# A change to a kernel

A Trainium2 kernel in Tile. Each change is traced through the code before it is run; then its result is given, and at the end why.

## The inputs

From the reference program:

~~~python
D_MODEL = 2048
BATCH = 1
SEQ = 256
DEPTH = 1
DEC_BATCH = 8
DEC_SEQ = 4
PAST_LEN = 2048
PAGE_SIZE = 128
HEAD_DIM = 64
D_RWKV = D_MODEL // 2
N_HEADS = D_RWKV // HEAD_DIM
RANK_W = 64
RANK_A = 64
RANK_G = 160
D_SHIFT = 3 * D_RWKV + RANK_W + RANK_A + RANK_G
D_POOL = D_MODEL // 2
POOL_WINDOWS = (2, 4, 8, 16)
N_POOL_GROUPS = len(POOL_WINDOWS)
POOL_GROUP = D_POOL // N_POOL_GROUPS
POOL_HIST = max(POOL_WINDOWS) - 1
D_IN = D_SHIFT + D_POOL + 2 * D_MODEL
D_FF = 5632
CONV_W = 3
NORM_EPS = 1e-6
GN_EPS = 64e-5
kernel_name = 'rwkv7_pool_gated_hybrid_step'
_first_inputs = setup_inputs
_narrow_inputs = setup_inputs
~~~

The reference program's inputs, by name, type and shape:

~~~text
x_prompt: float32 [1, 256, 2048]
x_sample: float32 [8, 4, 2048]
state_shift: float32 [1, 8, 1, 3360]
state_wkv: float32 [1, 8, 16, 64, 64]
state_pool: float32 [1, 8, 15, 1024]
state_conv: float32 [1, 8, 2, 5632]
norm_pre_mix: float32 [1, 2048]
w_in: float32 [1, 2048, 8480]
mu_shift: float32 [1, 3360]
w0: float32 [1, 1024]
w2: float32 [1, 64, 1024]
a0: float32 [1, 1024]
a2: float32 [1, 64, 1024]
g2: float32 [1, 160, 1024]
k_k: float32 [1, 1024]
k_a: float32 [1, 1024]
r_k: float32 [1, 16, 64]
lnx_w: float32 [1, 1024]
lnx_b: float32 [1, 1024]
w_branch_a: float32 [1, 1024, 2048]
pool_w: float32 [1, 4, 256, 256]
pool_scale: float32 [1, 1024]
w_branch_b: float32 [1, 1024, 2048]
w_out: float32 [1, 2048, 2048]
norm_post_mix: float32 [1, 2048]
norm_pre_ffn: float32 [1, 2048]
w_ffn_in: float32 [1, 2048, 11264]
conv_w: float32 [1, 3, 5632]
conv_b: float32 [1, 5632]
w_ffn_out: float32 [1, 5632, 2048]
norm_post_ffn: float32 [1, 2048]
~~~

## The kernel

This version passes the check below. Parts that the changes do not touch are left out, as marked.

~~~python
import math
from contextlib import ExitStack
import numpy as np
import concourse.bass as bass
import concourse.tile as tile
from concourse import mybir
from concourse._compat import with_exitstack
F32 = mybir.dt.float32
F32R = mybir.dt.float32r
AF = mybir.ActivationFunctionType
ALU = mybir.AluOpType
AX = mybir.AxisListType
PSUM = bass.MemoryType.PSUM
DRAM = bass.MemoryType.DRAM
P = 128
D = 2048
KD = D // P
TP = 256
NB = 8
NS = 4
N = TP + NB * NS
DR = 1024
DP = 1024
DFF = 5632
NF = DFF // P
C = 64
# ... lines 27 to 40 stand in the diff
    ("g1", 16), ("mu", NZ), ("w0", 8), ("a0", 8), ("kk", 8), ("ka", 8), ("rk", 8), ("lw", 8), ("lb", 8),
    ("psc", 8), ("g2", 16), ("g3", 16), ("cw0", NF), ("cw1", NF), ("cw2", NF), ("cb", NF), ("g4", 16),
):
    VEC[_n] = _o
    _o += _w
NVEC = _o
CON = {}
# ... lines 48 to 54 stand in the diff
NCON = _o
def constants():
    c = np.zeros((P, NCON), np.float32)
    def put(name, a):
        o, w = CON[name]
        c[:, o:o + w] = a
# ... lines 61 to 66 left out
    t = np.arange(64)[None, :]
    put("gmask", np.concatenate([i < t, i <= t], axis=1))
    s = (p % 32)[:, None]
    u = np.arange(32)[None, :]
    b = s % 8 == u % 8
# ... lines 72 to 79 stand in the diff
    return c
@with_exitstack
def hybrid_step(ctx: ExitStack, tc: tile.TileContext, t):
    nc = tc.nc
    act, dve, pool, pe = nc.scalar, nc.vector, nc.gpsimd, nc.tensor
    cst = ctx.enter_context(tc.tile_pool(name="cst", bufs=1))
    wp = ctx.enter_context(tc.tile_pool(name="wp", bufs=3))
    xp = ctx.enter_context(tc.tile_pool(name="xp", bufs=1))
    psa = ctx.enter_context(tc.tile_pool(name="psa", bufs=3, space=PSUM))
    psb = ctx.enter_context(tc.tile_pool(name="psb", bufs=3, space=PSUM))
    psg = ctx.enter_context(tc.tile_pool(name="psg", bufs=2, space=PSUM))
    drm = ctx.enter_context(tc.tile_pool(name="drm", bufs=2, space=DRAM))
    dmb = ctx.enter_context(tc.tile_pool(name="dmb", bufs=1, space=DRAM))
    units = []
    def add_units(ap, nk):
        first = len(units)
        for k0 in range(0, nk, UK):
            units.append((ap[:, k0:min(k0 + UK, nk), :], min(UK, nk - k0)))
        return list(range(first, len(units)))
    def add_together(aps):
        us = [[] for _ in aps]
        for k0 in range(0, KD, 4):
            for a, u in zip(aps, us):
                u.append(len(units))
# ... lines 104 to 124 stand in the diff
    for f0, nf in THIRDS:
        ins = []
        if f0 == 0:
            u = add_together([wf[0], wf[NF], wf[1], wf[NF + 1]])
            ins = [(u[0], u[1]), (u[2], u[3])]
        ins += [(add_units(wf[f], KD), add_units(wf[NF + f], KD)) for f in range(f0 + len(ins), f0 + nf)]
        outs = [add_units(t["w_ffn_out"][j][:, f0:f0 + nf, :], nf) for j in range(16)]
        seq_ffn.append((ins, outs))
    raw, parts = {}, {}
    cursor = {"load": 0, "split": 0}
    def load_to(u):
        while cursor["load"] <= min(u, len(units) - 1):
# ... lines 137 to 143 stand in the diff
    def split_to(u):
        while cursor["split"] <= min(u, len(units) - 1):
            i = cursor["split"]
            load_to(i)
# ... lines 148 to 155 stand in the diff
            cursor["split"] += 1
    side, waits, later = [], [0], []
    def defer(fn, slots=1):
        later.append([slots, fn])
    def advance():
        for e in later:
            e[0] -= 1
        while later and later[0][0] <= 0:
            later.pop(0)[1]()
        if waits[0] > 0:
            waits[0] -= 1
            return
        while side:
            try:
                n = next(side[0])
                waits[0] = (n or 1) - 1
                return
            except StopIteration:
                side.pop(0)
    def drain_later():
        while later:
            later.pop(0)[1]()
    def drain_side():
        drain_later()
        while side:
            for _ in side.pop(0):
                pass
        waits[0] = 0
    def three(ps, hi, lo, xh, xl, start, stop):
# ... lines 185 to 194 stand in the diff
            if j % 4 == 3 or j == nk - 1:
                advance()
        return k + nk
    def dense(us, xh, xl):
        ps = psa.tile([P, 512], F32, tag="acc", name="acc")
        n = sum(units[u][1] for u in us)
        k = 0
        for u in us:
            k = dense_unit(ps, u, xh, xl, k, n)
        return ps
    def dense_together(uss, xh, xl, pools):
        pss = [p.tile([P, 512], F32, tag=tag, name="acc") for p, tag in pools]
        for c in range(len(uss[0])):
            for ps, us in zip(pss, uss):
                dense_unit(ps, us[c], xh, xl, 4 * c, KD)
        return pss
    vec = cst.tile([P, NVEC], F32, name="vec")
    con = cst.tile([P, NCON], F32, name="con")
    xe = ExitStack()
    xr_p = xe.enter_context(tc.tile_pool(name="xr", bufs=1, side="right"))
    nc.scalar.dma_start(out=vec, in_=t["vec"])
    xr = []
    for q in range(4):
# ... lines 218 to 223 left out
        load_to(min(q + 2, 3))
    nc.scalar.dma_start(out=con, in_=t["con"])
    def v_(name, i, n=1):
        return vec[:, VEC[name] + i:VEC[name] + i + n]
    def c_(name):
# ... lines 229 to 252 stand in the diff
    acc = cst.tile([P, N], F32, tag="acc1", name="acc1")
    xh, xl = [None] * KD, [None] * KD
    def first_parts(k):
        xh[k], xl[k] = scaled_parts(k, xr[k], v_("g1", k))
    def first_squares(k):
# ... lines 258 to 260 left out
        sq = xr_p.tile([P, N], F32, tag="sq", name="sq", bufs=3)
# ... lines 262 to 265 left out
        dve.tensor_tensor(acc, acc, sq, op=ALU.add)
    def startup():
        for k in range(KD):
# ... lines 269 to 271 left out
            if k > 3 and k % 2:
                yield
    for k in range(2):
        first_parts(k)
    split_to(0)
    for k in range(2, 4):
# ... lines 278 to 338 stand in the diff
    sh_out = zp_.tile([P, NZ, 1 + NB], F32, name="sh_out")
    der = zp_.tile([P, 4, 8], F32, name="der")
    dve.tensor_scalar(der[:, 0], v_("w0", 0, 8), 0.5, None, op0=ALU.mult)
    dve.tensor_scalar(der[:, 1], v_("a0", 0, 8), 0.5, None, op0=ALU.mult)
    dve.tensor_scalar(der[:, 2], v_("ka", 0, 8), 0.5, None, op0=ALU.mult)
# ... lines 344 to 346 left out
    def shift_mix(z, ps, m, out, then=None):
        zt = zp_.tile([P, ZE], F32, tag="zt", name="zt", bufs=2)
        df = zp_.tile([P, N], F32, tag="df", name="df", bufs=2)
        pool.memset(zt[:m, 0:1], 0.0)
        pool.tensor_copy(zt[:m, ZB:ZB + NB], sh_st[:m, z, :])
        dve.tensor_tensor(zt[:m, 1:ZB], ps[:m, :TP], rst1[:m, :TP], op=ALU.mult)
        dve.tensor_tensor(zt[:m, ZB + NB:], ps[:m, TP:N], rst1[:m, TP:], op=ALU.mult)
        pool.tensor_tensor(df[:m, :TP], zt[:m, 0:TP], zt[:m, 1:ZB], op=ALU.subtract)
        pool.tensor_tensor(df[:m, TP:], zt[:m, ZB:ZE - NB], zt[:m, ZB + NB:], op=ALU.subtract)
        pool.tensor_copy(sh_out[:m, z, 0:1], zt[:m, ZB - 1:ZB])
        pool.tensor_copy(sh_out[:m, z, 1:], zt[:m, ZE - NB:])
        def mix():
            mu = vec[:m, VEC["mu"] + z:VEC["mu"] + z + 1]
            dve.scalar_tensor_tensor(out[:m, :TP], df[:m, :TP], mu, zt[:m, 1:ZB], op0=ALU.mult, op1=ALU.add)
            dve.scalar_tensor_tensor(out[:m, TP:], df[:m, TP:], mu, zt[:m, ZB + NB:], op0=ALU.mult, op1=ALU.add)
            if then:
                then()
        defer(mix, 1)
    ga_p = ye.enter_context(tc.tile_pool(name="gap", bufs=3))
    zwa, zg0, zg1 = (ga_p.tile([P, N], F32, tag="th", name=n) for n in ("zwa", "zg0", "zg1"))
    zg1 = zg1[0:96]
    zwa_h, zwa_l, zg0_h, zg0_l = (zp_.tile([P, N], F32R, name=n) for n in ("zwa_h", "zwa_l", "zg0_h", "zg0_l"))
    zg1_s = zp_.tile([96, N], F32R, name="zg1_s")
    def then_wa():
        act.activation(out=zwa[0:64], in_=zwa[0:64], func=AF.Tanh)
        exact_parts(zwa_h, zwa_l, zwa)
    def then_g(z):
        act.activation(out=z, in_=z, func=AF.Tanh, scale=0.5)
        dve.tensor_scalar(z, z, 0.5, 0.5, op0=ALU.mult, op1=ALU.add)
    def then_g0():
        then_g(zg0)
        exact_parts(zg0_h, zg0_l, zg0)
    def then_g1():
# ... lines 380 to 408 stand in the diff
    G = 2
    W2 = [P, G, N]
    NC2 = NCH * G
    HALF = (slice(0, 64), slice(64, 128))
    VR = (slice(0, 32), slice(96, 128))
    UR = (slice(32, 64), slice(64, 96))
# ... lines 415 to 443 stand in the diff
        for i in range(G):
            m = p0 + i
            for dst, h, row in ((thw, HALF[0], 0), (tha, HALF[1], 1)):
                ps = psb.tile([P, 512], F32, tag="s", name="ps_w")
                ms = slice(i * P, (i + 1) * P)
                three(ps[:, :N], lo_h[h, ms], lo_l[h, ms], zwa_h[h], zwa_l[h], True, True)
                act.activation(out=dst[:, i], in_=ps[:, :N], func=AF.Tanh, scale=0.5, bias=der[:, row, m:m + 1])
        ps = psb.tile([P, NC2 + G, 2], F32, tag="s", name="ps_n")
# ... lines 452 to 468 left out
        cum = kp.tile(W2, F32, tag="t3", name="cum")
        for i in range(G):
            dve.tensor_tensor_scan(cum[:, i, :TP], c_("scan"), ld[:, i, :TP], 0.0, op0=ALU.mult, op1=ALU.add)
# ... lines 472 to 489 left out
        pool.tensor_tensor(kq, kq, kx, op=ALU.mult)
# ... lines 491 to 498 left out
        KB = kp.tile([P, NCH, G, 2, C], F32, tag="KB", name="KB")
        KBs = kp.tile([P, G, 2, 32], F32, tag="KBs", name="KBs")
        rh = kp.tile(W2, F32R, tag="t0", name="rh")
        rl = kp.tile(W2, F32R, tag="t3", name="rl")
        for i in range(G):
            dve.scalar_tensor_tensor(rr[:, i], rr[:, i], v_("rk", p0 + i), kq[:, i], op0=ALU.mult, op1=ALU.mult)
        for eng, src, flip in ((dve, kq, 0), (pool, bb, 1)):
# ... lines 506 to 513 left out
        for src, flip in ((kq, 0), (bb, 1)):
# ... lines 515 to 545 left out
        dA = drm.tile([32, 32, 32], F32, tag="dA", name="dA")
        dW = drm.tile([32, 32, 32], F32, tag="dW", name="dW")
# ... lines 548 to 567 left out
        ps = psb.tile([P, 512], F32, tag="s", name="ps_v")
# ... lines 569 to 573 left out
        for par in range(2):
            act.copy(out=UV[HALF[par], :, par, :], in_=ps[HALF[par]].rearrange("p (a v) -> p a v", v=C))
        psv = psb.tile([P, G, C], F32, tag="s", name="ps_sv")
        for i, par in heads:
            h = HALF[par]
            pe.matmul(psv[VR[par], i], vv[h, i, TP:], ident[h, h], start=True, stop=True, tile_position=(h.start, VR[par].start))
# ... lines 580 to 588 stand in the diff
        psq = psb.tile([P, G, 2, 32], F32, tag="s", name="ps_sg")
        for i, par in heads:
            h = HALF[par]
            pe.matmul(psq[h, i], KBs[h, i].rearrange("p s t -> p (s t)"), AR[h, :, i, TP:], start=True, stop=True)
# ... lines 593 to 607 left out
        act.copy(out=BKs, in_=psk)
# ... lines 609 to 619 left out
        for i in range(G):
            pool.tensor_tensor(
                S0[:, i], S0[:, i], eP[:, i, N - NB:].unsqueeze(2).to_broadcast([P, NB, C]), op=ALU.mult
# ... lines 623 to 645 stand in the diff
        psx = psb.tile([P, G, C], F32, tag="s", name="ps_sx2")
        for i, par in heads:
# ... lines 648 to 659 left out
        for s in range(NS - 1):
            psl = psb.tile([P, G, C], F32, tag="s", name="ps_sl")
            src = UVs if s else Xs
# ... lines 663 to 680 left out
        uxs = kp.tile([P, G, NB, C], F32, tag="KB", name="ux")
# ... lines 682 to 688 left out
        for _ in inv:
            yield
        yield 2
        def sample_state(i):
            pst = psb.tile([P, NB, C], F32, tag="s", name="ps_st")
            for par in range(2):
                h = HALF[par]
# ... lines 696 to 701 stand in the diff
            for blk in range(2):
                q = par * 16 + blk * 8
                nc.sync.dma_start(
                    out=W[arow(par, blk), :, 32 * blk:32 * blk + 32], in_=dW[q:q + 8].rearrange("q i t -> i q t")
# ... lines 706 to 715 left out
        ps = psb.tile([P, 512], F32, tag="s", name="ps_q")
# ... lines 717 to 727 left out
        ps = psb.tile([P, 512], F32, tag="s", name="ps_w12")
# ... lines 729 to 750 left out
            X = kp.tile([P, G, C], F32, tag="X", name="X", bufs=2)
# ... lines 752 to 793 left out
        dve.tensor_tensor(Yt, Yt, st.to_broadcast([P, NY, C]), op=ALU.subtract)
        q2 = kp.tile([P, NY, C], F32, tag="t0", name="q2")
# ... lines 796 to 800 left out
        dve.tensor_tensor(Yt, Yt, st.to_broadcast([P, NY, C]), op=ALU.mult)
        yield 2
        Yc = kp.tile(W2, F32, tag="t1", name="Yc")
        for i in range(G):
# ... lines 805 to 813 left out
            dve.scalar_tensor_tensor(Yc[:, i], ps[:, :N], v_("lw", m), bv[:, i], op0=ALU.mult, op1=ALU.add)
        yield
        for i in range(G):
            m = p0 + i
            ms = slice(i * P, (i + 1) * P)
# ... lines 819 to 888 stand in the diff
        xq = ep.tile([P, 4, N], F32, tag=f"x2{q}", name=f"x2{q}")
        pool.dma_start(out=xq, in_=t["xT"][:, 4 * q:4 * q + 4, :])
        x2 += [xq[:, i] for i in range(4)]
    def square(src, name="sq"):
        sq = ep.tile([P, N], F32, tag="sq", name=name, bufs=3)
# ... lines 894 to 897 left out
    acc2 = ep.tile([P, N], F32, tag="accn", name="acc2")
    for j in range(16):
        ps = dense(seq_out[j], mh, ml)
        o = ep.tile([P, N], F32, tag=f"f{j}", name=f"og{j}")
        if j == 0:
            act.activation(out=acc2, in_=ps[:, :N], func=AF.Square)
        else:
            sq = square(ps[:, :N])
            if j < 15:
# ... lines 907 to 913 stand in the diff
        dve.tensor_tensor(og[k], og[k], rst2, op=ALU.mult)
        (dve if k % 4 == 0 else pool).tensor_tensor(x2[k], x2[k], og[k], op=ALU.add)
        xh[k], xl[k] = scaled_parts(k, x2[k], v_("g3", k))
    def second_squares(k):
        if k == 0:
            act.activation(out=acc3, in_=x2[0], func=AF.Square)
        else:
            sq = square(x2[k])
# ... lines 922 to 966 left out
        act.copy(out=h, in_=cv)
# ... lines 968 to 970 left out
    acc4 = ep.tile([P, N], F32, tag="accn", name="acc4")
    for third, (f0, nf) in enumerate(THIRDS):
        ins, outs = seq_ffn[third]
        ahl = []
        for fi in range(nf):
            if third == 0 and fi < 2:
                if fi == 0:
# ... lines 978 to 984 stand in the diff
                ahl.append(up_part(cv, pss[2 * fi + 1]))
            else:
                cv = gate_part(f0 + fi, dense(ins[fi][0], xh, xl))
                ahl.append(up_part(cv, dense(ins[fi][1], xh, xl)))
        ah, al = [a[0] for a in ahl], [a[1] for a in ahl]
        drain_later()
        if third == len(THIRDS) - 1:
            act.activation(out=warm, in_=c_("eps"), func=AF.Sqrt)
        for j in range(16):
# ... lines 994 to 999 left out
            if third == len(THIRDS) - 1:
                if j == 0:
                    act.activation(out=acc4, in_=f_sb[j], func=AF.Square)
                else:
                    sq = square(f_sb[j])
# ... lines 1005 to 1011 stand in the diff
        nc.sync.dma_start(out=t["o_y"][:, j, :], in_=f_sb[j])
_OUTS = {
    "o_y": (P, KD, N),
# ... lines 1015 to 1029 left out
def layout(inputs):
# ... lines 1031 to 1038 left out
    for g in range(4):
        for z in range(3):
            cols.append(r(z * DR + g * 256, z * DR + (g + 1) * 256))
    cols.append(r(DSH + DP, DSH + DP + D))
    out["w_in"] = _tiles(w, np.concatenate(cols))
    out["w_g1"] = np.tile(w[:, 3 * DR + 256:DSH].reshape(KD, P, 32), (1, 1, 3)).transpose(1, 0, 2)
    pw = i["pool_w"][0].reshape(4, 2, P, 2, P)
# ... lines 1046 to 1051 stand in the diff
    v = np.zeros((P, NVEC), np.float32)
    def put(name, a):
        n = -(-a.shape[-1] // P)
        b = np.zeros(n * P, np.float32)
        b[:a.shape[-1]] = a
        v[:, VEC[name]:VEC[name] + n] = b.reshape(n, P).T
# ... lines 1058 to 1060 left out
    for name, src in (("w0", "w0"), ("a0", "a0"), ("kk", "k_k"), ("ka", "k_a"), ("lw", "lnx_w"), ("lb", "lnx_b"),
                      ("psc", "pool_scale"), ("g2", "norm_post_mix"), ("g3", "norm_pre_ffn"), ("cb", "conv_b"),
                      ("g4", "norm_post_ffn")):
# ... lines 1064 to 1069 left out
    sh = np.zeros((NB, NZ * P), np.float32)
# ... lines 1071 to 1081 left out
def results(o):
    y = _rows(o["o_y"])
    y_p = y[None, :TP]
    y_s = y[TP:].reshape(NS, NB, D).transpose(1, 0, 2)
    sh = _rows(o["o_shift"])[:, :DSH]
    pw = o["o_pwkv"].reshape(2, C, 8, C).transpose(2, 0, 3, 1).reshape(1, 1, 16, C, C)
    sw = o["o_swkv"].reshape(2, C, 8, NB, C).transpose(3, 2, 0, 4, 1).reshape(1, NB, 16, C, C)
    pp = _rows(o["o_ppool"])[None, None]
# ... lines 1090 to 1094 left out
    return tuple(np.ascontiguousarray(a) for a in got)
# ... lines 1096 to 1110 left out
~~~

## The check

Each version is built for the chip and then run in the instruction-level simulator with its race detector on. The run must end, and the outputs must be finite and agree with the reference within bounds. A version can fail by a data race, a semaphore race, a deadlock, NaN or inf, wrong values, a read of memory that it has not written, or a refusal by the build. The simulator fills memory that was never written with NaN and refuses most reads of bytes that still belong to an earlier tile. Tile gives a tile its slot at its first write; tiles of one tag take their slots in the order in which the code first writes them, while other ready work may be reordered; a deadlock over slots is found when the kernel is built.

## Change 1, to the kernel above

~~~diff
--- before.py
+++ after.py
@@ -27,14 +27,19 @@
 NCH = TP // C
 DSH = 3 * DR + 64 + 64 + 160
 NZ = 27
+PORDER = (6, 7, 4, 5, 2, 3, 0, 1)
 WINS = (2, 4, 8, 16)
 HIST = 15
 EPS = 1e-6
 GN_EPS = 64e-5
 DCY = -0.5 * math.exp(-0.5)
-ORDER = (("rkv", 3), ("gate", 4), ("rkv", 1), ("gate", 12))
+UK = 4
+NSP = 8
+KA = 6
+ORDER = (
+    ("rkv", 1), ("pool", 1), ("b", 16), ("rkv", 1), ("rkv", 1), ("gate", 14), ("rkv", 1), ("gate", 2), ("ga", NSP - 1),
+)
 THIRDS = ((0, 16), (16, 16), (32, 12))
-UK = 8
 VEC = {}
 _o = 0
 for _n, _w in (
@@ -48,7 +53,7 @@
 _o = 0
 for _n, _w in (
     ("ident", 128), ("ones", 128), ("bones", 128), ("gmask", 128), ("smask", 64), ("bmask", 8),
-    ("scan", TP), ("inv0", 256), ("icnt", 16), ("eps", 1), ("gneps", 1),
+    ("scan", TP), ("inv0", 256), ("id8", 64), ("icnt", 16), ("eps", 1), ("gneps", 1),
 ):
     CON[_n] = (_o, _w)
     _o += _w
@@ -72,8 +77,9 @@
     put("smask", np.concatenate([b & (s < u), b & (s <= u)], axis=1))
     put("bmask", (p % 8)[:, None] == np.arange(8)[None, :])
     put("scan", (np.arange(TP) % C != 0)[None, :])
-    rows = 8 * (p // 32)[:, None, None] + np.arange(8)[None, :, None]
+    rows = 8 * (p % 4)[:, None, None] + np.arange(8)[None, :, None]
     put("inv0", (rows == np.arange(32)[None, None, :]).reshape(P, 256))
+    put("id8", np.eye(8).reshape(1, 64))
     put("icnt", (1.0 / (np.arange(16) + 1.0))[None, :])
     put("eps", EPS)
     put("gneps", GN_EPS)
@@ -104,21 +110,34 @@
                 units.append((a[:, k0:k0 + 4, :], 4))
         return us
     w_in = t["w_in"]
-    seq_pool = add_together([w_in[m] for m in range(3)]) + [add_units(w_in[m], KD) for m in range(3, 8)]
-    seq_lo = [add_units(w_in[24], KD), add_units(w_in[25], KD), add_units(t["w_g1"], KD)]
-    seq_pw = add_units(t["pool_w"], 16)
-    seq_rkv, seq_zgb, seq_bb = [], [], []
+    seq_lo = add_together([w_in[24], w_in[25], t["w_g1"]])
+    seq_pool, seq_pw, seq_rkv, seq_zgb, seq_bb, seq_zga = {}, {}, [], [], [], []
     for kind, n in ORDER:
         for _ in range(n):
             if kind == "rkv":
                 m = 26 + len(seq_rkv)
                 seq_rkv += [add_units(w_in[m + i], KD) for i in range(6)]
+            elif kind == "pool":
+                for q, m in enumerate(PORDER):
+                    seq_pool[m] = add_units(w_in[m], KD)
+                    if q % 2 == 0 and q:
+                        seq_pw[PORDER[q - 1] // 2] = add_units(t["pool_w"][:, 4 * (PORDER[q - 1] // 2):][:, :4], 4)
+                seq_zga.append(add_units(w_in[50], KD))
+                seq_pw[PORDER[-1] // 2] = add_units(t["pool_w"][:, 4 * (PORDER[-1] // 2):][:, :4], 4)
+            elif kind == "b":
+                seq_bb.append(add_units(t["w_branch_b"][len(seq_bb)], 8))
+            elif kind == "gate":
+                seq_zgb.append(add_units(w_in[8 + len(seq_zgb)], KD))
             else:
-                j = len(seq_zgb)
-                seq_zgb.append(add_units(w_in[8 + j], KD))
-                seq_bb.append(add_units(t["w_branch_b"][j], 8))
-    seq_zga = [add_units(w_in[50 + j], KD) for j in range(16)]
-    seq_ba = [add_units(t["w_branch_a"][j], 8) for j in range(16)]
+                seq_zga.append(add_units(w_in[50 + len(seq_zga)], KD))
+    seq_pa = [add_units(t["w_branch_a"][j][:, :KA], KA) for j in range(16)]
+    seq_ra = []
+    for j in range(NSP, 16):
+        seq_zga.append(add_units(w_in[50 + j], KD))
+        if j % 2:
+            seq_ra.append(add_units(t["w_branch_ar"][:, 2 * j - 2:2 * j + 2], 4)[0])
+    for j in range(0, NSP, 2):
+        seq_ra.append(add_units(t["w_branch_ar"][:, 2 * j:2 * j + 4], 4)[0])
     seq_out = [add_units(t["w_out"][j], KD) for j in range(16)]
     wf = t["w_ffn_in"]
     seq_ffn = []
@@ -137,7 +156,7 @@
             i = cursor["load"]
             ap, nk = units[i]
             m = ap.shape[2]
-            w = wp.tile([P, UK, P], F32, tag="raw", name="raw", bufs=4)
+            w = wp.tile([P, UK, P], F32, tag="raw", name="raw", bufs=7)
             nc.sync.dma_start(out=w[:, :nk, :m], in_=ap)
             raw[i] = w
             cursor["load"] += 1
@@ -148,8 +167,8 @@
             ap, nk = units[i]
             m = ap.shape[2]
             w = raw.pop(i)
-            hi = wp.tile([P, UK, P], F32R, tag="whi", name="whi")
-            lo = wp.tile([P, UK, P], F32R, tag="wlo", name="wlo")
+            hi = wp.tile([P, UK, P], F32R, tag="whi", name="whi", bufs=4)
+            lo = wp.tile([P, UK, P], F32R, tag="wlo", name="wlo", bufs=4)
             act.copy(out=hi[:, :nk, :m], in_=w[:, :nk, :m])
             dve.tensor_tensor(lo[:, :nk, :m], w[:, :nk, :m], hi[:, :nk, :m].bitcast(F32), op=ALU.subtract)
             parts[i] = (hi, lo)
@@ -185,10 +204,12 @@
         pe.matmul(ps, hi, xh, start=start, stop=False)
         pe.matmul(ps, hi, xl, start=False, stop=False)
         pe.matmul(ps, lo, xh, start=False, stop=stop)
+    def take(u):
+        split_to(u + 3)
+        load_to(u + 9)
+        return parts.pop(u)
     def dense_unit(ps, u, xh, xl, k, n):
-        split_to(u + 2)
-        load_to(u + 6)
-        hi, lo = parts.pop(u)
+        hi, lo = take(u)
         m, nk = units[u][0].shape[2], units[u][1]
         for j in range(nk):
             three(ps[:m, :N], hi[:, j, :m], lo[:, j, :m], xh[k + j], xl[k + j], k + j == 0, k + j == n - 1)
@@ -229,24 +250,19 @@
         o, w = CON[name]
         return con[:, o:o + w]
     ident, ones = c_("ident"), c_("ones")
-    def part_tiles(k):
-        return (
-            xp.tile([P, N], F32R, tag=f"xh{k}", name=f"xh{k}"),
-            xp.tile([P, N], F32R, tag=f"xl{k}", name=f"xl{k}"),
-        )
-    def scaled_parts(k, src, scale):
-        h, l = part_tiles(k)
+    def scaled_parts(k, src, scale, where=xp):
+        h, l = (where.tile([P, N], F32R, tag=f"x{p}{k}", name=f"x{p}{k}") for p in "hl")
         act.activation(out=h, in_=src, func=AF.Copy, scale=scale)
         dve.scalar_tensor_tensor(l, src, scale, h.bitcast(F32), op0=ALU.mult, op1=ALU.subtract)
         return h, l
     def exact_parts(h, l, src):
         act.copy(out=h, in_=src)
         dve.tensor_tensor(l, src, h.bitcast(F32), op=ALU.subtract)
-    def rstd_of(sums, name):
+    def rstd_of(sums, name, where):
         ps = psb.tile([P, 512], F32, tag="s", name="ps_rstd")
         for i, a in enumerate(sums):
             pe.matmul(ps[:, :N], ones, a, start=i == 0, stop=i == len(sums) - 1)
-        r = cst.tile([P, N], F32, tag=f"rstd_{name}", name=f"rstd_{name}")
+        r = where.tile([P, N], F32, tag=f"rstd_{name}", name=f"rstd_{name}")
         act.activation(out=r, in_=ps[:, :N], func=AF.Sqrt, scale=1.0 / D, bias=c_("eps"))
         dve.reciprocal(r, r)
         return r
@@ -278,61 +294,12 @@
         first_parts(k)
     split_to(1)
     side.append(startup())
-    pe1 = ExitStack()
-    pp = pe1.enter_context(tc.tile_pool(name="pp", bufs=4, side="right"))
-    phist = pp.tile([P, 8, HIST * NB], F32, name="phist", bufs=1)
-    pool.dma_start(out=phist, in_=t["st_pool"])
-    PZ = HIST
-    SZ = PZ + TP
-    ZW = SZ + (HIST + NS) * NB
-    dparts = {}
-    pool_out = pp.tile([P, 8, HIST], F32, name="pool_out", bufs=1)
-    def pool_front(m, ps, rst1):
-        zb = pp.tile([P, ZW], F32, tag="zb", name="zb")
-        pool.memset(zb[:, 0:PZ], 0.0)
-        pool.tensor_copy(zb[:, SZ:SZ + HIST * NB], phist[:, m, :])
-        dve.tensor_tensor(zb[:, PZ:SZ], ps[:, :TP], rst1[:, :TP], op=ALU.mult)
-        dve.tensor_tensor(zb[:, SZ + HIST * NB:], ps[:, TP:N], rst1[:, TP:], op=ALU.mult)
-        pool.tensor_copy(pool_out[:, m, :], zb[:, SZ - HIST:SZ])
-        pool.dma_start(out=t["o_spool"][:, m, :], in_=zb[:, ZW - HIST * NB:])
-        gi = m // 2
-        cur, sh = zb, 1
-        for lev in range(gi + 1):
-            nxt = pp.tile([P, ZW], F32, tag=f"win{lev % 2}", name=f"win{lev}")
-            a0 = 2 * sh - 1
-            pool.tensor_tensor(nxt[:, a0:SZ], cur[:, a0:SZ], cur[:, a0 - sh:SZ - sh], op=ALU.add)
-            pool.tensor_tensor(
-                nxt[:, SZ + a0 * NB:], cur[:, SZ + a0 * NB:], cur[:, SZ + (a0 - sh) * NB:ZW - sh * NB], op=ALU.add
-            )
-            cur, sh = nxt, 2 * sh
-        def back():
-            d = pp.tile([P, N], F32, tag="d", name="d")
-            win = WINS[gi]
-            dve.scalar_tensor_tensor(
-                d[:, :TP], cur[:, PZ:SZ], 1.0 / win, zb[:, PZ:SZ], op0=ALU.mult, op1=ALU.subtract
-            )
-            dve.scalar_tensor_tensor(
-                d[:, TP:], cur[:, SZ + HIST * NB:], 1.0 / win, zb[:, SZ + HIST * NB:], op0=ALU.mult, op1=ALU.subtract
-            )
-            o = CON["icnt"][0]
-            dve.tensor_tensor(d[:, :win - 1], cur[:, PZ:PZ + win - 1], con[:, o:o + win - 1], op=ALU.mult)
-            dve.tensor_tensor(d[:, :win - 1], d[:, :win - 1], zb[:, PZ:PZ + win - 1], op=ALU.subtract)
-            dh = pp.tile([P, N], F32R, tag=f"dh{m}", name="dh", bufs=1)
-            dl = pp.tile([P, N], F32R, tag=f"dl{m}", name="dl", bufs=1)
-            exact_parts(dh, dl, d)
-            dparts[m] = (dh, dl)
-        defer(back, 3)
-    pss = dense_together(seq_pool[:3], xh, xl, [(psa, "acc")] * 3)
-    rst1 = rstd_of([acc], "mix")
-    for m in range(3):
-        pool_front(m, pss[m], rst1)
-    for m in range(3, 8):
-        pool_front(m, dense(seq_pool[m], xh, xl), rst1)
-    pool.dma_start(out=t["o_ppool"], in_=pool_out)
     ye = ExitStack()
-    ya_p = ye.enter_context(tc.tile_pool(name="yap", bufs=1))
-    ya = [ya_p.tile([P, N], F32, tag=f"ya{m}", name=f"ya{m}") for m in range(8)]
-    yb_p = ye.enter_context(tc.tile_pool(name="ybp", bufs=1))
+    y_p = ye.enter_context(tc.tile_pool(name="yp", bufs=1))
+    def y_parts(m, name):
+        return tuple(y_p.tile([P, N], F32R, tag=f"y{p}{m}", name=f"{name}{p}") for p in "hl")
+    pss = dense_together(seq_lo, xh, xl, [(psa, "acc")] * 3)
+    rst1 = rstd_of([acc], "mix", cst)
     zp_ = ye.enter_context(tc.tile_pool(name="zp", bufs=1))
     sh_st = zp_.tile([P, NZ, NB], F32, name="sh_st")
     pool.dma_start(out=sh_st, in_=t["st_shift"])
@@ -380,29 +347,11 @@
         then_g(zg1)
         act.copy(out=zg1_s, in_=zg1)
         dve.tensor_tensor(zg1_s[32:64], zg1[32:64], zg1_s[32:64].bitcast(F32), op=ALU.subtract)
-    shift_mix(24, dense(seq_lo[0], xh, xl), P, zwa, then_wa)
-    shift_mix(25, dense(seq_lo[1], xh, xl), P, zg0, then_g0)
     pool.memset(sh_out[:, 26, :], 0.0)
-    shift_mix(26, dense(seq_lo[2], xh, xl), 96, zg1, then_g1)
+    shift_mix(24, pss[0], P, zwa, then_wa)
+    shift_mix(25, pss[1], P, zg0, then_g0)
     drain_later()
-    yb = []
-    for u in seq_pw:
-        split_to(u + 2)
-        load_to(u + 6)
-        hi, lo = parts.pop(u)
-        for b in range(4):
-            m = (u - seq_pw[0]) * 4 + b
-            gi = m // 2
-            ps = psa.tile([P, 512], F32, tag="acc", name="acc")
-            for k in range(2):
-                dh, dl = dparts[2 * gi + k]
-                three(ps[:, :N], hi[:, 2 * b + k, :], lo[:, 2 * b + k, :], dh, dl, k == 0, k == 1)
-            yh = yb_p.tile([P, N], F32R, tag=f"yh{m}", name="yh")
-            yl = yb_p.tile([P, N], F32R, tag=f"yl{m}", name="yl")
-            act.activation(out=yh, in_=ps[:, :N], func=AF.Copy, scale=v_("psc", m))
-            dve.scalar_tensor_tensor(yl, ps[:, :N], v_("psc", m), yh.bitcast(F32), op0=ALU.mult, op1=ALU.subtract)
-            yb.append((yh, yl))
-    pe1.close()
+    shift_mix(26, pss[2], 96, zg1, then_g1)
     xe.close()
     pe2 = ExitStack()
     kp = pe2.enter_context(tc.tile_pool(name="kp", bufs=1, side="right"))
@@ -415,29 +364,18 @@
     def arow(par, blk):
         o = (64 if par == 0 else 0) + 32 * blk
         return slice(o, o + 32)
-    def wkv_group(g, rr, kx, vv):
+    def wkv_group(g, rr, kx, vv, lora):
         p0 = G * g
         heads = [(i, par) for i in range(G) for par in range(2)]
         gc = slice(p0 * P, (p0 + G) * P)
-        low = kp.tile([P, 3, G * P], F32, tag="Ab", name="low")
-        lora, g2a, g2b = low[:, 0], low[:, 1], low[0:96, 2]
-        nc.sync.dma_start(out=lora, in_=t["lora"][:, gc])
-        nc.sync.dma_start(out=g2a, in_=t["g2a"][:, gc])
-        nc.sync.dma_start(out=g2b, in_=t["g2b"][:, gc])
         kkr = kp.tile(W2, F32, tag="t2", name="kkr")
         sq = kp.tile(W2, F32, tag="t3", name="sq")
         for i in range(G):
             act.activation(out=kkr[:, i], in_=kx[:, i], func=AF.Copy, scale=v_("kk", p0 + i))
         act.activation(out=sq, in_=kkr, func=AF.Square)
         yield 2
-        lo_h, lo_l, ga_h, ga_l = (
-            kp.tile([P, G * P], F32R, tag=n, name=n) for n in ("lo_h", "lo_l", "ga_h", "ga_l")
-        )
-        gb_s = kp.tile([96, G * P], F32R, tag="gb_s", name="gb_s")
+        lo_h, lo_l = (kp.tile([P, G * P], F32R, tag=n, name=n) for n in ("lo_h", "lo_l"))
         exact_parts(lo_h, lo_l, lora)
-        exact_parts(ga_h, ga_l, g2a)
-        act.copy(out=gb_s, in_=g2b)
-        dve.tensor_tensor(gb_s[64:96], g2b[64:96], gb_s[64:96].bitcast(F32), op=ALU.subtract)
         yield
         thw = kp.tile(W2, F32, tag="t0", name="thw")
         tha = kp.tile(W2, F32, tag="t1", name="tha")
@@ -580,9 +518,10 @@
         for par in range(2):
             act.copy(out=UVs[VR[par]], in_=psv[VR[par]])
         yield 2
-        Ab = kp.tile([P, 32, 32], F32, tag="Ab", name="Ab")
+        Af = kp.tile([P, 33 * 32], F32, tag="Ab", name="Ab")
+        Ab = Af[:, :1024].rearrange("p (a b) -> p a b", a=32)
         for rg in range(4):
-            nc.sync.dma_start(out=Ab[rg * 32:(rg + 1) * 32], in_=dA)
+            nc.sync.dma_start(out=Ab[rg::4], in_=dA)
         S0 = kp.tile([P, G, NB, C], F32, tag="S0", name="S0")
         nc.sync.dma_start(out=S0, in_=t["st_wkv"][:, p0:p0 + G])
         Gs = kp.tile([P, G, 2, 32], F32, tag="Gs", name="Gs")
@@ -623,23 +562,46 @@
             )
         yield
         def inverse():
-            dve.memset(Ab.rearrange("p a b -> p (a b)")[:, 0:1024:33], 1.0)
+            dve.memset(Af[:, 0:1024:33], 1.0)
+            Ax = Af.rearrange("p (j x) -> p j x", j=4)
             wt = kp.tile([P, 2, 8, 32], F32, tag="t5", name="wt")
-            Wb, tmp = wt[:, 0], wt[:, 1]
-            dve.tensor_copy(Wb, c_("inv0").rearrange("p (a b) -> p a b", a=8))
-            for tt in range(1, 32):
+            Wb, Dg = wt[:, 0], wt[:, 1].rearrange("p a b -> p (a b)").rearrange("p (j r t) -> p j r t", j=4, r=8)
+            E = c_("inv0").rearrange("p (a b) -> p a b", a=8)
+            dve.tensor_copy(Dg, c_("id8").rearrange("p (r t) -> p r t", r=8).unsqueeze(1).to_broadcast([P, 4, 8, 8]))
+            tmp = kp.tile([P, 4, 8, 8], F32, tag="t0", name="tmp")
+            for tt in range(1, 8):
                 n = tt + 1
                 dve.tensor_tensor(
-                    tmp[:, :, :n], Wb[:, :, :n], Ab[:, :n, tt].unsqueeze(1).to_broadcast([P, 8, n]), op=ALU.mult
+                    tmp[:, :, :, :n], Dg[:, :, :, :n], Ax[:, :, tt:tt + 32 * n - 31:32].unsqueeze(2).to_broadcast([P, 4, 8, n]), op=ALU.mult
                 )
-                dve.tensor_reduce(out=Wb[:, :, tt], in_=tmp[:, :, :n], op=ALU.add, axis=AX.X)
-                if tt in (7, 13, 18, 22, 26, 29):
+                dve.tensor_reduce(out=Dg[:, :, :, tt], in_=tmp[:, :, :, :n], op=ALU.add, axis=AX.X)
+                if tt in (4, 7):
                     yield
-            for rg in range(4):
-                pool.dma_start(
-                    out=dW[:, 8 * rg:8 * rg + 8, :].rearrange("q i t -> q (i t)"),
-                    in_=Wb[rg * 32:(rg + 1) * 32].rearrange("p i t -> p (i t)"),
+            def product(out, a, b, n):
+                big = kp.tile([P, 8, 8, n], F32, tag="KB", name="big")
+                dve.tensor_tensor(
+                    big, a.unsqueeze(2).to_broadcast([P, 8, 8, n]),
+                    b.rearrange("p s t -> p t s").unsqueeze(1).to_broadcast([P, 8, 8, n]), op=ALU.mult,
                 )
+                dve.tensor_reduce(out=out, in_=big, op=ALU.add, axis=AX.X)
+            T = kp.tile([P, 2, 8, 8], F32, tag="t3", name="T")
+            for j in range(4):
+                cs = slice(8 * j, 8 * j + 8)
+                if j == 0:
+                    src = E[:, :, cs]
+                else:
+                    lo_ = 16 if j == 3 else 0
+                    product(T[:, 0], Wb[:, :, lo_:8 * j], Ab[:, lo_:8 * j, cs], 8 * j - lo_)
+                    dve.tensor_tensor(T[:, 0], T[:, 0], T[:, 1] if j == 3 else E[:, :, cs], op=ALU.add)
+                    src = T[:, 0]
+                product(Wb[:, :, cs], src, Dg[:, j], 8)
+                if j == 1:
+                    product(T[:, 1], Wb[:, :, 0:16], Ab[:, 0:16, 24:32], 16)
+                    dve.tensor_tensor(T[:, 1], T[:, 1], E[:, :, 24:32], op=ALU.add)
+                yield
+            pool.dma_start(
+                out=dW.rearrange("q (r i) t -> (q r) (i t)", r=4), in_=Wb.rearrange("p i t -> p (i t)")
+            )
         inv = inverse()
         next(inv)
         Xs = kp.tile([P, G, C], F32, tag="Xs", name="Xs")
@@ -696,6 +658,15 @@
                 pe.matmul(pst[h], BKs[h, i], ux[i][h], start=True, stop=True)
             dve.tensor_tensor(S0[:, i], S0[:, i], pst, op=ALU.add)
             pool.dma_start(out=t["o_swkv"][:, p0 + i], in_=S0[:, i])
+        low = kp.tile([P, 2, G * P], F32, tag="Ab", name="low")
+        g2a, g2b = low[:, 0], low[0:96, 1]
+        nc.sync.dma_start(out=g2a, in_=t["g2a"][:, gc])
+        nc.sync.dma_start(out=g2b, in_=t["g2b"][:, gc])
+        ga_h, ga_l = (kp.tile([P, G * P], F32R, tag=n, name=n) for n in ("ga_h", "ga_l"))
+        gb_s = kp.tile([96, G * P], F32R, tag="gb_s", name="gb_s")
+        exact_parts(ga_h, ga_l, g2a)
+        act.copy(out=gb_s, in_=g2b)
+        dve.tensor_tensor(gb_s[64:96], g2b[64:96], gb_s[64:96].bitcast(F32), op=ALU.subtract)
         W = kp.tile([P, NC2, C], F32, tag="W", name="W")
         pool.memset(W, 0.0)
         for par in range(2):
@@ -819,70 +790,171 @@
             ps = psb.tile([P, 512], F32, tag="s", name="ps_gate")
             three(ps[:, :N], ga_h[:, ms], ga_l[:, ms], zg0_h, zg0_l, True, False)
             pe.matmul(ps[:, :N], gb_s[:, ms], zg1_s, start=False, stop=True)
-            dve.tensor_tensor(ya[m], Yc[:, i], ps[:, :N], op=ALU.mult)
+            dve.tensor_tensor(Yc[:, i], Yc[:, i], ps[:, :N], op=ALU.mult)
+            ya[m] = y_parts(m, "ya")
+            exact_parts(*ya[m], Yc[:, i])
         yield
     bones_r = zp_.tile([P, P], F32R, name="bones_r")
     act.copy(out=bones_r, in_=c_("bones"))
     mB = [dmb.tile([P, N], F32, tag=f"mB{j}", name=f"mB{j}") for j in range(16)]
     tga = [dmb.tile([P, N], F32, tag=f"tga{j}", name=f"tga{j}") for j in range(16)]
+    ya = {}
     def rkv(g):
+        lora = kp.tile([P, G * P], F32, tag="lora", name="lora")
+        nc.sync.dma_start(out=lora, in_=t["lora"][:, G * g * P:G * (g + 1) * P])
         tl = {n: kp.tile(W2, F32, tag=n, name=n, bufs=2) for n in ("rr", "kx", "vv")}
         for zi, n in enumerate(("rr", "kx", "vv")):
             for i in range(G):
                 ps = dense(seq_rkv[g * 6 + zi * 2 + i], xh, xl)
                 shift_mix(zi * 8 + G * g + i, ps, P, tl[n][:, i])
         drain_later()
-        side.append(wkv_group(g, tl["rr"], tl["kx"], tl["vv"]))
-    def gate_b(j):
-        ps = dense(seq_zgb[j], xh, xl)
+        side.append(wkv_group(g, tl["rr"], tl["kx"], tl["vv"], lora))
+    pe1 = ExitStack()
+    pp = pe1.enter_context(tc.tile_pool(name="pp", bufs=2))
+    PZ = HIST
+    SZ = PZ + TP
+    ZW = SZ + (HIST + NS) * NB
+    dparts = {}
+    pool_out = pp.tile([P, 8, HIST], F32, name="pool_out", bufs=1)
+    def pool_front(m, ps):
+        phist = pp.tile([P, HIST * NB], F32, tag="phist", name="phist")
+        pool.dma_start(out=phist, in_=t["st_pool"][:, m, :])
+        zb = pp.tile([P, ZW], F32, tag="zb", name="zb")
+        pool.memset(zb[:, 0:PZ], 0.0)
+        pool.tensor_copy(zb[:, SZ:SZ + HIST * NB], phist)
+        dve.tensor_tensor(zb[:, PZ:SZ], ps[:, :TP], rst1[:, :TP], op=ALU.mult)
+        dve.tensor_tensor(zb[:, SZ + HIST * NB:], ps[:, TP:N], rst1[:, TP:], op=ALU.mult)
+        pool.tensor_copy(pool_out[:, m, :], zb[:, SZ - HIST:SZ])
+        pool.dma_start(out=t["o_spool"][:, m, :], in_=zb[:, ZW - HIST * NB:])
+        gi = m // 2
+        cur, sh = zb, 1
+        for lev in range(gi + 1):
+            nxt = pp.tile([P, ZW], F32, tag=f"win{lev % 2}", name=f"win{lev}", bufs=1)
+            a0 = 2 * sh - 1
+            pool.tensor_tensor(nxt[:, a0:SZ], cur[:, a0:SZ], cur[:, a0 - sh:SZ - sh], op=ALU.add)
+            pool.tensor_tensor(
+                nxt[:, SZ + a0 * NB:], cur[:, SZ + a0 * NB:], cur[:, SZ + (a0 - sh) * NB:ZW - sh * NB], op=ALU.add
+            )
+            cur, sh = nxt, 2 * sh
+        def back():
+            d = pp.tile([P, N], F32, tag="d", name="d")
+            win = WINS[gi]
+            dve.scalar_tensor_tensor(
+                d[:, :TP], cur[:, PZ:SZ], 1.0 / win, zb[:, PZ:SZ], op0=ALU.mult, op1=ALU.subtract
+            )
+            dve.scalar_tensor_tensor(
+                d[:, TP:], cur[:, SZ + HIST * NB:], 1.0 / win, zb[:, SZ + HIST * NB:], op0=ALU.mult, op1=ALU.subtract
+            )
+            o = CON["icnt"][0]
+            dve.tensor_tensor(d[:, :win - 1], cur[:, PZ:PZ + win - 1], con[:, o:o + win - 1], op=ALU.mult)
+            dve.tensor_tensor(d[:, :win - 1], d[:, :win - 1], zb[:, PZ:PZ + win - 1], op=ALU.subtract)
+            dh = pp.tile([P, N], F32R, tag=f"dh{m % 4}", name="dh", bufs=1)
+            dl = pp.tile([P, N], F32R, tag=f"dl{m % 4}", name="dl", bufs=1)
+            exact_parts(dh, dl, d)
+            dparts[m] = (dh, dl)
+        defer(back, 3)
+    yb = [None] * 8
+    def pool_product(gi):
+        u = seq_pw[gi][0]
+        hi, lo = take(u)
+        for b in range(2):
+            m = 2 * gi + b
+            ps = psa.tile([P, 512], F32, tag="acc", name="acc")
+            for k in range(2):
+                dh, dl = dparts[2 * gi + k]
+                three(ps[:, :N], hi[:, 2 * b + k, :], lo[:, 2 * b + k, :], dh, dl, k == 0, k == 1)
+            yb[m] = y_parts(m, "yb")
+            yh, yl = yb[m]
+            act.activation(out=yh, in_=ps[:, :N], func=AF.Copy, scale=v_("psc", m))
+            dve.scalar_tensor_tensor(yl, ps[:, :N], v_("psc", m), yh.bitcast(F32), op0=ALU.mult, op1=ALU.subtract)
+    def pooling(_):
+        for q, m in enumerate(PORDER):
+            pool_front(m, dense(seq_pool[m], xh, xl))
+            if q % 2 == 0 and q:
+                pool_product(PORDER[q - 1] // 2)
+        gate_a(0)
+        pool_product(PORDER[-1] // 2)
+        pool.dma_start(out=t["o_ppool"], in_=pool_out)
+    def product_b(j):
+        ps = dense(seq_bb[j], [y[0] for y in yb], [y[1] for y in yb])
+        bj = ga_p.tile([P, N], F32, tag="th", name="bj")
+        act.copy(out=bj, in_=ps[:, :N])
+        pool.dma_start(out=mB[j], in_=bj)
+    def tanh_gate(us):
+        ps = dense(us, xh, xl)
         th = ga_p.tile([P, N], F32, tag="th", name="th")
         dve.tensor_tensor(th, ps[:, :N], rst1, op=ALU.mult)
         act.activation(out=th, in_=th, func=AF.Tanh, scale=0.5)
-        ps = dense(seq_bb[j], [y[0] for y in yb], [y[1] for y in yb])
-        dve.scalar_tensor_tensor(th, th, 1.0, ps[:, :N], op0=ALU.add, op1=ALU.mult)
-        pool.dma_start(out=mB[j], in_=th)
-    done = {"rkv": 0, "gate": 0}
+        return th
+    bin_ = {}
+    def fetch_b(j):
+        if j < 16 and j not in bin_:
+            bin_[j] = ga_p.tile([P, N], F32, tag="bj", name="bj", bufs=2)
+            pool.dma_start(out=bin_[j], in_=mB[j])
+    def gate_b(j):
+        fetch_b(j)
+        fetch_b(j + 1)
+        th = tanh_gate(seq_zgb[j])
+        def merge():
+            dve.scalar_tensor_tensor(th, th, 1.0, bin_[j], op0=ALU.add, op1=ALU.mult)
+            pool.dma_start(out=mB[j], in_=th)
+        defer(merge, 1)
+    def gate_a(j):
+        pool.dma_start(out=tga[j], in_=tanh_gate(seq_zga[j]))
+    kinds = {"rkv": rkv, "pool": pooling, "b": product_b, "gate": gate_b, "ga": gate_a}
+    done = {k: 0 for k in kinds}
+    done["ga"] = 1
     for kind, n in ORDER:
         for _ in range(n):
-            (rkv if kind == "rkv" else gate_b)(done[kind])
+            kinds[kind](done[kind])
             done[kind] += 1
+    pe1.close()
     pool.dma_start(out=t["o_shift"], in_=sh_out)
+    drain_later()
+    while len(ya) < KA:
+        advance()
+    pA = [dmb.tile([P, N], F32, tag=f"pA{j}", name=f"pA{j}") for j in range(16)]
     for j in range(16):
-        ps = dense(seq_zga[j], xh, xl)
-        th = ga_p.tile([P, N], F32, tag="th", name="th")
-        dve.tensor_tensor(th, ps[:, :N], rst1, op=ALU.mult)
-        act.activation(out=th, in_=th, func=AF.Tanh, scale=0.5)
-        pool.dma_start(out=tga[j], in_=th)
+        ps = dense(seq_pa[j], [ya[m][0] for m in range(KA)], [ya[m][1] for m in range(KA)])
+        bj = ga_p.tile([P, N], F32, tag="th", name="pa")
+        act.copy(out=bj, in_=ps[:, :N])
+        pool.dma_start(out=pA[j], in_=bj)
     drain_side()
     pe2.close()
-    mh, ml = [], []
     ep = ctx.enter_context(tc.tile_pool(name="ep", bufs=1, side="right"))
-    yah, yal = [], []
-    for m in range(8):
-        h = ep.tile([P, N], F32R, tag=f"f{m}", name=f"yah{m}")
-        l = ep.tile([P, N], F32R, tag=f"f{8 + m}", name=f"yal{m}")
-        exact_parts(h, l, ya[m])
-        yah.append(h)
-        yal.append(l)
-    tin = []
-    def fetch(j):
-        if j < 16:
-            a = ep.tile([P, N], F32, tag="tga", name="tga", bufs=3)
-            b = ep.tile([P, N], F32, tag="mb", name="mb", bufs=3)
-            pool.dma_start(out=a, in_=tga[j])
-            pool.dma_start(out=b, in_=mB[j])
-            tin.append((a, b))
-    fetch(0)
-    fetch(1)
-    for j in range(16):
-        fetch(j + 2)
-        ps = dense(seq_ba[j], yah, yal)
-        th, mb = tin[j]
-        dve.scalar_tensor_tensor(th, th, 1.0, ps[:, :N], op0=ALU.add, op1=ALU.mult)
-        dve.tensor_tensor(th, th, mb, op=ALU.add)
-        h, l = scaled_parts(j, th, 0.5)
-        mh.append(h)
-        ml.append(l)
+    rest = [ya[m] for m in range(KA, 8)]
+    tin = {}
+    jorder = list(range(NSP, 16)) + list(range(NSP))
+    def fetch(q):
+        if q < 16:
+            j = jorder[q]
+            r = [ep.tile([P, N], F32, tag=f"in{i}", name="min", bufs=4) for i in range(3 if j < NSP else 2)]
+            for d, s_ in zip(r, (mB[j], pA[j], tga[j])):
+                pool.dma_start(out=d, in_=s_)
+            tin[j] = r
+    for q in range(2):
+        fetch(q)
+    me = ExitStack()
+    mp = me.enter_context(tc.tile_pool(name="mp", bufs=1, side="right"))
+    mhl = {}
+    fresh = {}
+    for q in range(0, 16, 2):
+        js = jorder[q:q + 2]
+        for j in js:
+            fetch(q + 2 + j - js[0])
+            fresh[j] = tanh_gate(seq_zga[j]) if j >= NSP else tin[j][2]
+        hi, lo = take(seq_ra[q // 2])
+        for b, j in enumerate(js):
+            ps = psa.tile([P, 512], F32, tag="acc", name="acc")
+            for k in range(2):
+                three(ps[:, :N], hi[:, 2 * b + k], lo[:, 2 * b + k], rest[k][0], rest[k][1], k == 0, k == 1)
+            mb, pa = tin[j][:2]
+            th = fresh[j]
+            dve.tensor_tensor(pa, pa, ps[:, :N], op=ALU.add)
+            dve.scalar_tensor_tensor(th, th, 1.0, pa, op0=ALU.add, op1=ALU.mult)
+            pool.tensor_tensor(th, th, mb, op=ALU.add)
+            mhl[j] = scaled_parts(j, th, 0.5, mp)
+    mh, ml = [mhl[j][0] for j in range(16)], [mhl[j][1] for j in range(16)]
     ye.close()
     x2, og = [], []
     for q in range(4):
@@ -907,7 +979,8 @@
                 dve.tensor_tensor(acc2, acc2, sq, op=ALU.add)
         act.activation(out=o, in_=ps[:, :N], func=AF.Copy, scale=v_("g2", j))
         og.append(o)
-    rst2 = rstd_of([acc2, sq], "post")
+    me.close()
+    rst2 = rstd_of([acc2, sq], "post", ep)
     acc3 = ep.tile([P, N], F32, tag="accn3", name="acc3")
     xh, xl = [None] * KD, [None] * KD
     def second_parts(k):
@@ -978,7 +1051,7 @@
                     uss = [u for pair in ins[:2] for u in pair]
                     pss = dense_together(uss, xh, xl, [(psa, "acc")] * 3 + [(psg, "g")])
                     drain_side()
-                    rst3 = rstd_of([acc3], "ffn")
+                    rst3 = rstd_of([acc3], "ffn", ep)
                     history()
                 cv = gate_part(f0 + fi, pss[2 * fi])
                 drain_later()
@@ -1005,7 +1078,7 @@
                     if j < 15:
                         pool.tensor_tensor(acc4, acc4, sq, op=ALU.add)
     pool.dma_start(out=t["o_conv"], in_=cout)
-    rst4 = rstd_of([acc4, sq], "end")
+    rst4 = rstd_of([acc4, sq], "end", ep)
     for j in range(16):
         dve.scalar_tensor_tensor(f_sb[j], f_sb[j], v_("g4", j), rst4, op0=ALU.mult, op1=ALU.mult)
         (pool if j % 3 else dve).tensor_tensor(f_sb[j], f_sb[j], x2[j], op=ALU.add)
@@ -1046,6 +1119,7 @@
     out["pool_w"] = pw.transpose(2, 0, 3, 1, 4).reshape(P, 16, P)
     for n in ("w_branch_b", "w_branch_a", "w_out", "w_ffn_in", "w_ffn_out"):
         out[n] = _tiles(i[n][0], None)
+    out["w_branch_ar"] = out["w_branch_a"][:, :, KA:].transpose(1, 0, 2, 3).reshape(P, 16 * (8 - KA), P)
     out["lora"] = np.concatenate([i["w2"][0], i["a2"][0]], axis=0)
     out["g2a"] = i["g2"][0, :P]
     out["g2b"] = np.tile(i["g2"][0, P:], (3, 1))
~~~

### Trace

1. Hunks, in order.
- Constants: `PORDER`, `UK = 4`, `NSP`, `KA`, new `ORDER`; `id8` (64 columns), `inv0` rows by `p % 4`.
- Unit lists: `seq_lo` first and together; pool, pool_w, b, gate, ga, `seq_pa`, `seq_ra`.
- `raw` 7 slots, `whi`/`wlo` 4 each; `take` splits to u+3 and loads to u+9.
- `scaled_parts` and `rstd_of` take a pool.
- Pooling moves behind the first rkv, into left pool `pp`; `win` and `dh`/`dl` tags shrink.
- `yh{m}`/`yl{m}` in `yp` serve both yb and ya.
- `lora` is fetched in `rkv`; `low` (g2a, g2b) comes later under tag `Ab`.
- `Ab` becomes a view of `Af` [P,1056], filled at partitions `rg::4`; blocked inverse with tags `t0`, `t3`, `t5`, `KB`; one DMA to `dW`.
- mB is written by `product_b` and reread by `gate_b`; new `pA`; tail with `mp`, `in0..2`; layout adds `w_branch_ar`.

2. Weight rings. At take(u), units up to u+3 are split: u..u+3, four `whi` slots. take(0) splits 0..3; take(1) splits 4 into the slot of unit 0, whose matmuls are already emitted. Raw after take(u): u+4..u+9, six of seven. `raw[i]` goes to the split before its slot recurs. This closes.

3. Does consumption follow unit order? Pool units: m6, m7, m4, pw3, m5, m2, pw2, m3, m0, pw1, m1, zga0, pw0. `pooling` runs dense 6, dense 7, dense 4, product 3, and so on, ending dense 1, `gate_a(0)`, product 0. Equal. `done["ga"] = 1` with seven trips gives 1..7, as the builder appends. Tail: zga8, zga9, ra (`2*9-2 = 16` to 20), ..., zga15, its ra, then ra for 0, 2, 4, 6. `jorder` gives the same sequence. `w_branch_ar` holds j at 2j, 2j+1, and `hi[:, 2*b + k]` picks them. `seq_pa` has 4+2 tiles, matching six ya entries.

4. Are `dparts` ready? `back` is deferred 3 slots and a dense makes four advances. back(7) fires within dense(4), before `pool_product(3)`; back(1) fires within `gate_a(0)`. `dh{m%4}`: m=2 reuses the tag of m=6 only in dense(3), after product 3. `win` with one slot: cur(6) is read by back(6) in dense(7), before `pool_front(7)` writes. pool_w: index 4gi+2b+k equals 2m+k. No fault.

5. First dense. `seq_lo` interleaves three accumulators over four chunks, 12 advances; startup yields at k=5,7,...,15, so chunk c finds its xh. w_g1 has m=96 and `ps[:m]` follows. `xe.close()` comes after startup has run out. Mix 26 is deferred into rkv(0), where `then_g1` fills zg1_s before the gate matmul.

6. Inverse addresses. `Ax` splits 1056 into four runs of 264 = 8·32+8, so block j begins at its diagonal. For tt=1: columns 1 and 33; for tt=7: up to 231, and 792+231 = 1023 at j=3. Elements 1024..1055 of `Af`, never written, are never read. The memset steps 33 up to 1023. Every `Af` read is thus backed by DMA.

7. Inverse arithmetic. The old recurrence is W = E + W·A (strict). New: D_j solves each diagonal block from `id8`, with entries below the diagonal staying zero. W_j = (E_j + W_{<j}A_{<j,j})D_j. j=0 uses E; j=1 sums s 0..7; j=2 sums 0..15; j=3 sums 16..23 and adds `T[:, 1]`, made at j=1 from 0..15 plus E. Complete. Partition 4q+rg holds rows 8rg.., agreeing with `inv0`, `Ab[rg::4]` and `(q r)` of dW. The partition step is in dim 0 of the DMA, the dimension the Trainium skill's DMA page says partitions are taken from. Compute operands have at most three free dimensions and step one partition.

8. Tag `KB`, one slot. `big` [P,8,8,16] is 4096 bytes, equal to `KB`. `uxs` takes that tag before `for _ in inv`, and `sample_state` reads it later; `big` tiles traced after `uxs` wait for those reads. Could the reads wait for `big`? `sample_state` needs BKs, ux, S0 and a `psb` slot, none data-dependent on W. A cycle needs its `ps_st` to come behind a `ps_q` that waits on W. The calls, the reads of W and any further `next(inv)` are left out, so the printed lines give no cycle, only the hazard. This stays open.

9. Tag `yh{m}`. yb[0], yb[1] are written at the end of pooling, 36 advances after group 0 is queued. If ya[0] were traced sooner, yb would wait on it and `product_b` behind it would stall. Group 0's printed yields, inverse included, come to fewer than that, but many lies in omitted lines, the whole chunk loop among them; all four groups formerly shared about 256 slots. Likely later than 36, not proved. With yb first, ya waits for `product_b(15)`, which depends on no group.

10. `lora`, one slot: rkv(2) writes before group 1's reader is traced. That reader depends on group 0 and kp slots, none on lora(2), and ready work may pass the waiting DMA. `bj` with two slots: fetch_b(j+1) waits for merge(j-1), whose inputs th and bin(j-1) come earlier. No cycle.

11. DRAM tiles. mB[j] is written, read, rewritten, read; the accesses are to one tile, so Tile orders them. pA likewise. `while len(ya) < KA` ends because `side` holds groups 0..3 in order. ya[6], ya[7] exist after `drain_side()`, before `rest`.

12. Tail slots. `in0`/`in1` hold q..q+3, four slots. `fresh` holds two of three `th` slots. `mp` sits above `ep` on the right and closes first; `pp` is the left top and closes before `ye`.

13. Space in the kp phase, by difference: wp -10240, cst about -3200, y -9216, ga +2304, pp +19728, kp about +1152: some +0.5 KiB. The tail adds 36 KiB of `mp`, but the old total cannot be formed.

14. ya parts come from `exact_parts` with `act.copy` into F32R tiles, as matmul inputs need.

15. Weighing. Indexing, arithmetic and orders close. The residual risk is a slot cycle, through `KB` between `uxs` and `big` or through `yh0`; no printed line completes one. The riskiest new access is the strided diagonal read of `Af`, closed by `tt:tt + 32 * n - 31:32`. The forecast is a pass, with deadlock as the runner-up.

Verdict before the run: it passes the check (chance of passing: 66 in 100).

### Result

The version passed the check.

## Why change 1 passed

A near version deadlocked:

~~~text
DeadlockException: Deadlock detected!
Tile min_9983 (needed by I-9986, InstDMACopy from kernel.py::913) is waiting for a slot of tag 'in2' of pool 'ep' (bufs=4); all of that tag's slots are held by min_9739, min_9821, min_9937, min_9943.
Tile xh8_9331 (needed by I-9333, InstActivation from kernel.py::259) is waiting for a slot of tag 'xh8' (without tag= or offset=, a tile's tag is its name) of pool 'xp' (bufs=1); all of that tag's slots are held by xh8_241.
Tile xh9_9345 (needed by I-9347, InstActivation from kernel.py::259) is waiting for a slot of tag 'xh9' (without tag= or offset=, a tile's tag is its name) of pool 'xp' (bufs=1); all of that tag's slots are held by xh9_248.
[cut]
~~~

From that version to this one (the hunks that bear on the fault; 10 others are left out):

~~~diff
--- before.py
+++ after.py
@@ -250,11 +251,6 @@
         return con[:, o:o + w]
     ident, ones = c_("ident"), c_("ones")
-    def part_tiles(k):
-        return (
-            xp.tile([P, N], F32R, tag=f"xh{k}", name=f"xh{k}"),
-            xp.tile([P, N], F32R, tag=f"xl{k}", name=f"xl{k}"),
-        )
-    def scaled_parts(k, src, scale):
-        h, l = part_tiles(k)
+    def scaled_parts(k, src, scale, where=xp):
+        h, l = (where.tile([P, N], F32R, tag=f"x{p}{k}", name=f"x{p}{k}") for p in "hl")
         act.activation(out=h, in_=src, func=AF.Copy, scale=scale)
         dve.scalar_tensor_tensor(l, src, scale, h.bitcast(F32), op0=ALU.mult, op1=ALU.subtract)
@@ -915,4 +935,6 @@
     for q in range(2):
         fetch(q)
+    me = ExitStack()
+    mp = me.enter_context(tc.tile_pool(name="mp", bufs=1, side="right"))
     mhl = {}
     fresh = {}
@@ -932,5 +954,5 @@
             dve.scalar_tensor_tensor(th, th, 1.0, pa, op0=ALU.add, op1=ALU.mult)
             pool.tensor_tensor(th, th, mb, op=ALU.add)
-            mhl[j] = scaled_parts(j, th, 0.5)
+            mhl[j] = scaled_parts(j, th, 0.5, mp)
     mh, ml = [mhl[j][0] for j in range(16)], [mhl[j][1] for j in range(16)]
     ye.close()
@@ -958,4 +980,5 @@
         act.activation(out=o, in_=ps[:, :N], func=AF.Copy, scale=v_("g2", j))
         og.append(o)
+    me.close()
     rst2 = rstd_of([acc2, sq], "post", ep)
     acc3 = ep.tile([P, N], F32, tag="accn3", name="acc3")
~~~

The easiest place to break is the tail loop. It calls `tanh_gate(seq_zga[j])` for j = 8..15, and each call reads all sixteen `xh`/`xl`. The same loop writes the merged parts of earlier j. What keeps this right is `mhl[j] = scaled_parts(j, th, 0.5, mp)`: the merged parts get tiles of their own in `mp`, and the old `xh8` lives on in `xp`.

The near version called `scaled_parts(j, th, 0.5)`, which took tag `xh8` of `xp` (bufs=1). Its message names that wait: `xh8_9331` needs the slot held by `xh8_241`. That tile is still to be read by the gates of j = 10..15.

Those gates cannot all run first. `th` has three slots: j = 8, 9 and 10 fill them, and j = 11 needs the one that `scaled_parts(8)` would free. The `th` link is likely, since the message is cut. The wait on `in2` fits as a consequence: its four holders are j = 0..3, and j = 4 asks for a fifth.

The kernel before the change traced all sixteen `seq_zga` products before any merged part. The rule comes from the message and the code: a slot is freed only after its tile's last access, here its last reader.

On a chip. No chip run of this version is shown, and a pass in the simulator leaves that open.

The trace in hindsight. The pass was reached without the deciding point. Step 12 counts `in0`, `in1` and `th` and places `mp`, but does not ask what `xh8` would suffer in `xp`. Step 15 calls the diagonal read the riskiest access, while the near run points to the tail.

Step 9 is false in "about 256 slots": the old order gave 72 (rkv), 96 (gates) and 64 (zga) advances after group 0 was queued, 232 in all. The step did not rest on it.

Steps 8 and 9 left slot cycles on `KB` and `yh0` open because of left-out lines; the pass settles both for the build. The space total that step 13 could not form is settled too. Its printed differences recount to +528 bytes.

To carry over. When a change interleaves the last readers of single-slot tiles with writes of new tiles, check whether the new tiles take the same tag, and whether the remaining readers need a slot that only those writes free.
